# A change to a kernel

A Trainium2 kernel in raw Bass. Each change is traced through the code before it is run; then its result is given, and at the end why.

## The inputs

From the reference program:

~~~python
D_MODEL = 1024
BATCH = 1
SEQ = 512
DEPTH = 2
CHUNK = 64
N_MIXERS = 2
EPS = 1e-6
A_HEADS = 16
A_HEAD_DIM = 64
A_KV_HEADS = 2
A_GROUP = A_HEADS // A_KV_HEADS
A_WINDOW = 128
A_WINDOW_CHUNKS = A_WINDOW // CHUNK
ROPE_THETA = 500000.0
ROPE_DIM = A_HEAD_DIM // 4
A_Q_COLS = A_HEADS * A_HEAD_DIM
A_KV_COLS = A_KV_HEADS * A_HEAD_DIM
A_IN_COLS = A_Q_COLS + 2 * A_KV_COLS
R_HEADS = 4
R_QK_DIM = D_MODEL // R_HEADS
R_V_DIM = 2 * D_MODEL // R_HEADS
R_ROT_BASE = 10000.0
R_QK_COLS = R_HEADS * R_QK_DIM
R_V_COLS = R_HEADS * R_V_DIM
R_IN_COLS = 2 * R_QK_COLS + 2 * R_V_COLS
D_FF = 2816
CONV_WIDTH = 3
N_A_LAYERS = (DEPTH + 1) // 2
N_B_LAYERS = DEPTH // 2
kernel_name = "hybrid_swa_sink_retention_convffn"
_drawn_inputs = setup_inputs
def setup_inputs(seed: int = 0) -> dict:
    key = jax.random.key(seed)
    ks = jax.random.split(key, 14)
    f32 = jnp.float32
    def w(k, shape, fan_in):
        return jax.random.normal(k, shape, f32) * (fan_in ** -0.5)
    return {
        "x": jax.random.normal(ks[0], (BATCH, SEQ, D_MODEL), f32),
        "norm1_g": 1.0 + 0.02 * jax.random.normal(ks[1], (DEPTH, D_MODEL), f32),
        "norm2_g": 1.0 + 0.02 * jax.random.normal(ks[2], (DEPTH, D_MODEL), f32),
        "attn_w_qkv": w(ks[3], (N_A_LAYERS, D_MODEL, A_IN_COLS), D_MODEL),
        "attn_w_o": w(ks[4], (N_A_LAYERS, A_Q_COLS, D_MODEL), A_Q_COLS),
        "attn_q_gain": 1.0 + 0.02 * jax.random.normal(ks[5], (N_A_LAYERS, A_HEAD_DIM), f32),
        "attn_k_gain": 1.0 + 0.02 * jax.random.normal(ks[6], (N_A_LAYERS, A_HEAD_DIM), f32),
        "attn_sinks": 0.5 * jax.random.normal(ks[7], (N_A_LAYERS, A_HEADS), f32),
        "ret_w_in": w(ks[8], (N_B_LAYERS, D_MODEL, R_IN_COLS), D_MODEL),
        "ret_w_o": w(ks[9], (N_B_LAYERS, R_V_COLS, D_MODEL), R_V_COLS),
        "ffn_w_up": w(ks[10], (DEPTH, D_MODEL, 2 * D_FF), D_MODEL),
        "ffn_conv_w": w(ks[11], (DEPTH, CONV_WIDTH, 1, 2 * D_FF), CONV_WIDTH),
        "ffn_conv_b": 0.01 * jax.random.normal(ks[12], (DEPTH, 2 * D_FF), f32),
        "ffn_w_down": w(ks[13], (DEPTH, D_FF, D_MODEL), D_FF),
    }
def setup_inputs(seed=0):
    import zlib
    import numpy as np
    out = dict(_drawn_inputs(seed))
    spreads = {}
    factors = {'attn_q_gain': 8.0,
     'attn_k_gain': 8.0,
     'attn_sinks': 8.0,
     'ffn_conv_b': 4.667,
     'norm2_g': 2.923}
    for name, (base, spread) in spreads.items():
        noise = np.random.default_rng([zlib.crc32(name.encode()), seed]).standard_normal(out[name].shape)
        drawn = base * np.exp(spread * noise) if base else spread * noise
        out[name] = __import__('jax').numpy.asarray(drawn.astype(out[name].dtype))
    for name, factor in factors.items():
        out[name] = (out[name] * factor).astype(out[name].dtype)
    return out
~~~

## The kernel

This version passes the check below. Parts that the changes do not touch are left out, as marked.

~~~python
from contextlib import ExitStack
import numpy as np
import concourse.bass as bass
from concourse import mybir
F32 = mybir.dt.float32
F32R = mybir.dt.float32r
ALU = mybir.AluOpType
ACT = mybir.ActivationFunctionType
AX = mybir.AxisListType
P = 128
D = 1024
S = 512
KT = D // P
PT = S // P
EPS = 1e-6
CHUNK = 64
NCH = S // CHUNK
A_DH, A_KVH = 64, 2
A_ROT = A_DH // 4
A_SCALE = A_DH ** -0.5
ROPE_THETA = 500000.0
R_HEADS = 4
R_QK = D // R_HEADS
R_V = 2 * D // R_HEADS
R_BASE = 10000.0
RV_T = R_V // P
D_FF = 2816
FT = D_FF // P
KH = FT // 2
UW = 2048
DW = KH * P
KVC = 256
KV_ACT = 3
WARM_COLS = 256
WARM_MMS = 6
PAIR_KV = 0
PAIR_Q = 1
PAIR_WO = 3
PAIR_UP = (5, 40)
PAIR_DN = (5 + FT // 2, 40 + FT // 2)
PAIR_RET = PAIR_DN[0] + KT
assert PAIR_RET == 24 and PAIR_RET + 4 * R_HEADS == PAIR_UP[1]
C_DMAS = 6
NORM_A, NORM_F0, NORM_R, NORM_F1 = range(4)
SQ_BASE = (0, KT, 2 * KT, 3 * KT + R_HEADS * RV_T)
SQ_HEAD = 3 * KT
XE_WH, XE_WO, XE_DN0 = 0, KT, 2 * KT
XE_RO = 3 * KT
XE_DN1 = 3 * KT + R_HEADS * KT
TD_QKV = 0
TD_WO = 9
TD_UP0 = TD_WO + 12
TD_RO = TD_UP0 + FT
TD_UP1 = TD_RO + 6 * R_HEADS
ST_A, ST_F0, ST_R, ST_HEAD, ST_F1 = 0, 1, 2, 3, 3 + R_HEADS
BC_F0, BC_R, BC_HEAD, BC_F1 = 0, 1, 2, 2 + R_HEADS
def trunk(nc, xT, w_kv, w_q, w_ao, w_up0, w_dn0, w_ret, w_up1, w_dn1, gains, conv, gain_col, gain_rot, sinks,
          ident_d, rot_a, rot_r, decay, out):
    ctx = ExitStack()
    with ctx:
        def sb(name, shape, dt=F32, scope=ctx):
            return scope.enter_context(nc.sbuf_tensor(name, shape, dt))
        def sem(name):
            return ctx.enter_context(nc.semaphore(name))
# ... lines 65 to 79 left out
        rcol = sb("rcol", [P, 2, PT])
        rbc = sb("rbc", [P, 2, S])
        ps = ctx.enter_context(nc.psum_tensor("ps", [P, 8, S], F32))
# ... lines 83 to 155 left out
        w_hi_ok, w_lo_ok, w_used = sem("w_hi_ok"), sem("w_lo_ok"), sem("w_used")
        tile_done = sem("tile_done")
        h_hi_ok, h_ready = sem("h_hi_ok"), sem("h_ready")
        sq_ok, ssum_ok = sem("sq_ok"), sem("ssum_ok")
        col_done, var_ok, r_ok, bc_done, bc_ok = (sem(n) for n in ("col_done", "var_ok", "r_ok", "bc_done", "bc_ok"))
        xe_ok = sem("xe_ok")
        v_ok, ve_ok = sem("v_ok"), sem("ve_ok")
        evar_ok = sem("evar_ok")
        ksq_ok, kss_ok, kvar_ok, ks_ok, kn_ok, krot_ok = (sem(n) for n in (
# ... lines 165 to 184 left out
        def q_bank(n):
            return (4, 6, 5, 7)[n] if n < PT else 6 + n % 2
        def q_sums(eng, n):
            if n % PT < PT - 1:
                eng.wait_ge(tile_done, TD_QKV + 3 * (n // PT + 1) + n % PT + 1)
            else:
                eng.wait_ge(w_used, 2 * (n // PT + 2))
        def w_sums(eng, h, m):
            if m % 4 < 3:
                eng.wait_ge(tile_done, TD_WO + 3 * (2 * h + m // 4) + m % 4 + 1)
            else:
                eng.wait_ge(w_used, 2 * (PAIR_WO + h) + m // 4 + 1)
        def w_bank(h, m):
            return m % 4 if h else 6 + m % 2
        def score_bank(g, par):
            return 2 * (g % 2) + par
        KT_BANK, TT_BANK, PV_BANK = 2, 4, 5
        GROUPS = [(g // NCH, g % NCH) for g in range(A_KVH * NCH)]
        def kv_cols(k):
            return 1, slice(k * KVC, (k + 1) * KVC)
# ... lines 205 to 215 left out
        def _(sp):
            def load(src, pair, s, cols):
                sp.wait_ge(w_lo_ok, 2 * pair + s - 1)
                sp.dma_start(raw[:, s, 0:cols], src).then_inc(w_loaded[s], 16)
            for k in range(KT):
# ... lines 221 to 223 left out
                if k + 1 >= KV_ACT:
                    kv_load(sp, k + 1)
            sp.dma_start(raw[:, 0, 0:UW // 2], w_q[0][:, 0:UW // 2]).then_inc(q_in, 16)
            sp.dma_start(raw[:, 0, UW // 2:UW], w_q[0][:, UW // 2:UW]).then_inc(w_loaded[0], 16 * (PAIR_Q + 1))
            load(w_q[1], PAIR_Q, 1, UW)
            for s in range(2):
                load(w_q[2 + s], PAIR_Q + 1, s, UW)
            for j in range(2):
                for s in range(2):
                    load(w_ao[2 * j + s], PAIR_WO + j, s, UW)
            def rows(src, i):
                return src[bass.ds(i, 1), :, :].rearrange("o p f -> (o p) f")
            def mlp(layer, w_up, w_dn):
                with sp.Fori(0, FT // 2) as j:
                    for s in range(2):
                        load(rows(w_up, 2 * j + s), PAIR_UP[layer] + j, s, UW)
                with sp.Fori(0, KT) as j:
                    for s in range(2):
                        load(rows(w_dn, 2 * j + s), PAIR_DN[layer] + j, s, DW)
            mlp(0, w_up0, w_dn0)
            with sp.Fori(0, 4 * R_HEADS) as j:
                for s in range(2):
                    load(rows(w_ret, 2 * j + s), PAIR_RET + j, s, UW)
            mlp(1, w_up1, w_dn1)
            for m in range(KT):
                sp.wait_ge(xe_ok, XE_DN1 + m + 1)
                sp.dma_start(out[m], x[:, m, :]).then_inc(o_out, 16)
            sp.wait_ge(o_out, 16 * KT)
        @block.scalar
        def _(act):
            act.dma_start(gain[:, :, :], gains).then_inc(g_in, 16)
            for k in range(1, KV_ACT):
                kv_load(act, k)
            def split(pair, s, cols):
                act.wait_ge(w_loaded[s], 16 * (pair + 1))
                act.wait_ge(w_used, 2 * pair + s - 1)
                nc.scalar.activation(w_hi[:, s, 0:cols], raw[:, s, 0:cols], ACT.Copy).then_inc(w_hi_ok, 1)
            def hi_part(norm, m):
                nc.scalar.activation(h_hi[:, m, :], x[:, m, :], ACT.Copy,
                                     scale=gain[:, norm, m:m + 1]).then_inc(h_hi_ok, 1)
            def hi_tile(norm, m):
                hi_part(norm, m)
                square(SQ_BASE[norm], m, x[:, m, :])
            def square(base, m, src):
                n = base + m
                if not (isinstance(n, int) and n < 2):
                    act.wait_ge(ssum_ok, n - 1)
                nc.scalar.activation(sq[:, m % 2, :], src, ACT.Square).then_inc(sq_ok, 1)
            def broadcast_out(n, which, bank=7):
                act.wait_ge(bc_done, n + 1)
                nc.scalar.activation(rbc[:, which, :], ps[:, bank, :], ACT.Copy).then_inc(bc_ok, 1)
            act.wait_ge(warm_ok, 1)
            nc.scalar.activation(warm[:, :], warm[:, :], ACT.Copy)
# ... lines 277 to 292 left out
            def x_square(k):
                nc.scalar.activation(xsq[:, k, :], x[:, k, :], ACT.Square).then_inc(sq_ok, 1)
# ... lines 295 to 411 left out
            def mlp(layer, last_layer):
                up, dn = PAIR_UP[layer], PAIR_DN[layer]
                def up_pair(j, s, cols, first=False):
                    i = 2 * j + s
                    f = FT * layer + i
                    if first and s == 0:
                        broadcast_out(BC_F1 if layer else BC_F0, 0)
                    for ab in range(2):
                        act.wait_ge(u_ok, 2 * f + ab + 1)
                        c = cvec[:, layer, bass.ds(i, 1), 4 * ab + 2:4 * ab + 4].rearrange("p o f -> p (o f)")
                        nc.scalar.activation(y[:, ab, :], u[:, ab, 2:S + 2], ACT.Identity,
                                             scale=c[:, 0:1], bias=c[:, 1:2]).then_inc(yb_ok, 1)
                    split(up + j + 1, s, cols)
                    act.wait_ge(y_ok, 2 * f + 1)
                    nc.scalar.activation(y[:, 0, :], y[:, 0, :], ACT.Gelu).then_inc(ge_ok, 1)
                    act.wait_ge(gp_ok, f + 1)
                    nc.scalar.activation(g_hi[:, bass.ds(i, 1), :].rearrange("p o f -> p (o f)"), gp[:, :],
                                         ACT.Copy).then_inc(ghi_ok, 1)
                for s in range(2):
                    up_pair(0, s, UW, first=True)
                with act.Fori(1, FT // 2 - 1) as j:
                    for s in range(2):
                        up_pair(j, s, UW)
                for s in range(2):
                    up_pair(FT // 2 - 1, s, DW)
                def down(m, e, cols):
                    if cols:
                        split(dn + m + 1, 0, cols)
                    if not last_layer:
                        act.wait_ge(ssum_ok, SQ_BASE[NORM_R] + m - 1)
                        act.wait_ge(xe_ok, XE_DN0 + m + 1)
                        gv = gain[:, NORM_R, bass.ds(m, 1)]
                        nc.scalar.activation(h_hi[:, bass.ds(m, 1), :].rearrange("p o f -> p (o f)"),
                                             x[:, bass.ds(m, 1), :].rearrange("p o f -> p (o f)"), ACT.Copy,
                                             scale=gv).then_inc(h_hi_ok, 1)
                        nc.scalar.activation(sq[:, e, :], x[:, bass.ds(m, 1), :].rearrange("p o f -> p (o f)"),
                                             ACT.Square).then_inc(sq_ok, 1)
                    if cols:
                        split(dn + m + 1, 1, cols)
                with act.Fori(0, KT // 2 - 1) as j:
                    for e in range(2):
                        down(2 * j + e, e, DW)
                down(KT - 2, 0, DW)
                down(KT - 1, 1, 0 if last_layer else UW)
            mlp(0, False)
            def qkvg(h, first):
                p0 = PAIR_RET if first else PAIR_RET + 4 * h - 1
                pv = PAIR_RET + 1 if first else p0 + 2
                split(p0 + 1, 0, UW)
                rotated(h, 0)
                split(p0 + 1, 1, UW)
                rotated(h, 1)
                if not first:
                    for s in range(2):
                        split(p0 + 2, s, UW)
                split(pv + 1, 0, UW)
                act.wait_ge(w_used, 2 * pv + 2)
                for t in range(PT):
                    nc.scalar.activation(v_hi[:, t, :], ps[:, 4 + t, :], ACT.Copy,
                                         scale=rcol[:, 0, t:t + 1]).then_inc(vhi_ok, 1)
                split(pv + 1, 1, UW)
                for t in range(PT):
                    w = S - t * P
                    act.wait_ge(pf_ok, 4 * h + t + 1)
                    nc.scalar.activation(p_hi[:, t, 0:w], pf[:, t % 2, 0:w], ACT.Copy).then_inc(phi_ok, 1)
                for m in range(2):
                    gate(h, m)
                split(pv + 2, 0, UW)
                for m in range(RV_T):
                    act.wait_ge(o_done, 4 * h + m + 1)
                    square(SQ_HEAD + 4 * h, m, ps[:, m, :])
                gate(h, 2)
                broadcast_out(BC_HEAD + h, 1, bank=5)
                for m in range(2):
                    out_hi(h, m)
                gate(h, 3)
                for m in range(2, RV_T):
                    out_hi(h, m)
                split(pv + 2, 1, UW)
            def gate(h, m):
                act.wait_ge(gx_ok, 4 * h + m + 1)
                nc.scalar.activation(sg[:, m, :], sg[:, m, :], ACT.Silu).then_inc(sg_ok, 1)
            def out_hi(h, m):
                act.wait_ge(ot_ok, 4 * h + m + 1)
                nc.scalar.activation(o_hi[:, m, :], sg[:, m, :], ACT.Copy).then_inc(ohi_ok, 1)
            def rotated(h, s):
                for i in range(2):
                    act.wait_ge(rot_ok, 4 * h + 2 * s + i + 1)
                    nc.scalar.activation(qk_hi[:, 2 * s + i, :], rt[:, 2 * i, :], ACT.Copy).then_inc(qhi_ok, 1)
            act.wait_ge(w_used, 2 * PAIR_RET)
            act.dma_start(tab, rot_r).then_inc(r_in, 16)
            act.dma_start(dec[:, :, :], decay).then_inc(r_in, 16)
            broadcast_out(BC_R, 0)
            qkvg(0, True)
            with act.Fori(1, R_HEADS) as h:
                qkvg(h, False)
            for m in range(KT):
                act.wait_ge(xe_ok, XE_RO + KT * (R_HEADS - 1) + m + 1)
                hi_part(NORM_F1, m)
                square(SQ_BASE[NORM_F1], m, x[:, m, :])
# ... lines 512 to 516 left out
        def _(dve):
            def split(pair, s, cols):
                dve.wait_ge(w_hi_ok, 2 * pair + s + 1)
                nc.vector.tensor_tensor(w_lo[:, s, 0:cols], raw[:, s, 0:cols], w_hi[:, s, 0:cols].bitcast(F32),
                                        ALU.subtract).then_inc(w_lo_ok, 1)
            def lo_tile(norm, m, xm, hm, lm, g):
                dve.wait_ge(h_hi_ok, KT * norm + m + 1)
                nc.vector.scalar_tensor_tensor(lm, xm, g, hm.bitcast(F32), ALU.mult,
                                               ALU.subtract).then_inc(h_ready, 1)
            def lo_static(norm, m):
                lo_tile(norm, m, x[:, m, :], h_hi[:, m, :], h_lo[:, m, :], gain[:, norm, m:m + 1])
            def variance(n, which, width, bank=6):
                dve.wait_ge(col_done, n + 1)
                nc.vector.tensor_scalar(var[:, which, :], ps[:, bank, 0:PT], 1.0 / width, EPS, ALU.mult,
                                        ALU.add).then_inc(var_ok, 1)
            def add_tile(m, bank):
                nc.vector.tensor_tensor(x[:, m, :], ps[:, bank, :], x[:, m, :], ALU.add).then_inc(xe_ok, 1)
# ... lines 534 to 557 left out
            def x_variance():
                variance(ST_A, 0, D, bank=5)
                dve.wait_ge(var_ok, ST_A + 1)
                nc.vector.tensor_scalar(evar[:, :], var[:, 0, :], EPS, None, ALU.mult).then_inc(evar_ok, 1)
# ... lines 562 to 628 left out
            def add_half(h, m):
                w_sums(dve, h, m)
                add_tile(m, w_bank(h, m))
# ... lines 632 to 736 left out
            def mlp(layer, last_layer):
                up, dn = PAIR_UP[layer], PAIR_DN[layer]
                td = (TD_UP0, TD_UP1)[layer]
                def up_pair(j, s, cols, first=False):
                    i = 2 * j + s
                    f = FT * layer + i
                    c = cvec[:, layer, bass.ds(i, 1), :].rearrange("p o f -> p (o f)")
                    if first and s == 0:
                        variance(ST_F1 if layer else ST_F0, 0, D)
                        dve.wait_ge(cst, 4 + layer)
                        dve.wait_ge(bc_ok, (BC_F1 if layer else BC_F0) + 1)
                    dve.wait_ge(tile_done, td + i + 1)
                    nc.vector.tensor_tensor(u[:, 0, 2:S + 2], ps[:, 2 * s, :], rbc[:, 0, :], ALU.mult).then_inc(u_ok, 1)
                    dve.wait_ge(w_used, 2 * (up + j) + s + 1)
                    nc.vector.tensor_tensor(u[:, 1, 2:S + 2], ps[:, 2 * s + 1, :], rbc[:, 0, :],
                                            ALU.mult).then_inc(u_ok, 1)
                    for ab in range(2):
                        dve.wait_ge(yb_ok, 2 * f + ab + 1)
                        nc.vector.scalar_tensor_tensor(y[:, ab, :], u[:, ab, 1:S + 1], c[:, 4 * ab + 1:4 * ab + 2],
                                                       y[:, ab, :], ALU.mult, ALU.add).then_inc(y1_ok, 1)
                    for ab in range(2):
                        dve.wait_ge(y1_ok, 2 * f + ab + 1)
                        nc.vector.scalar_tensor_tensor(y[:, ab, :], u[:, ab, 0:S], c[:, 4 * ab:4 * ab + 1],
                                                       y[:, ab, :], ALU.mult, ALU.add).then_inc(y_ok, 1)
                    split(up + j + 1, s, cols)
                    dve.wait_ge(ge_ok, f + 1)
                    dve.wait_ge(y_ok, 2 * f + 2)
                    nc.vector.tensor_tensor(gp[:, :], y[:, 0, :], y[:, 1, :], ALU.mult).then_inc(gp_ok, 1)
                    dve.wait_ge(ghi_ok, f + 1)
                    gi = (slice(None), bass.ds(i, 1), slice(None))
                    nc.vector.tensor_tensor(g_lo[gi].rearrange("p o f -> p (o f)"), gp[:, :],
                                            g_hi[gi].rearrange("p o f -> p (o f)").bitcast(F32),
                                            ALU.subtract).then_inc(glo_ok, 1)
                for s in range(2):
                    up_pair(0, s, UW, first=True)
                with dve.Fori(1, FT // 2 - 1) as j:
                    for s in range(2):
                        up_pair(j, s, UW)
                for s in range(2):
                    up_pair(FT // 2 - 1, s, DW)
                def down(m, e, cols):
                    if cols:
                        split(dn + m + 1, 0, cols)
                    dve.wait_ge(w_used, 2 * (dn + m) + 2)
                    xm = x[:, bass.ds(m, 1), :].rearrange("p o f -> p (o f)")
                    nc.vector.tensor_tensor(xm, ps[:, 4 + e, :], xm, ALU.add).then_inc(xe_ok, 1)
                    if not last_layer:
                        lo_tile(NORM_R, m, xm, h_hi[:, bass.ds(m, 1), :].rearrange("p o f -> p (o f)"),
                                h_lo[:, bass.ds(m, 1), :].rearrange("p o f -> p (o f)"),
                                gain[:, NORM_R, bass.ds(m, 1)])
                    if cols:
                        split(dn + m + 1, 1, cols)
                with dve.Fori(0, KT // 2 - 1) as j:
                    for e in range(2):
                        down(2 * j + e, e, DW)
                down(KT - 2, 0, DW)
                down(KT - 1, 1, 0 if last_layer else UW)
            mlp(0, False)
            def rotary(p, s, h, first=False):
                dve.wait_ge(w_used, 2 * p + s + 1)
                if first:
                    dve.wait_ge(csr_ok, 2)
                if s == 1:
                    dve.wait_ge(qlo_ok, 4 * h + 2)
                a, b = ps[:, 4 + 2 * s, :], ps[:, 5 + 2 * s, :]
                nc.vector.tensor_tensor(rt[:, 0, :], a, csr[:, 0, :], ALU.mult)
                nc.vector.tensor_tensor(rt[:, 1, :], b, csr[:, 1, :], ALU.mult).then_inc(rt_ok, 1)
                nc.vector.tensor_tensor(rt[:, 2, :], b, csr[:, 0, :], ALU.mult)
                nc.vector.tensor_tensor(rt[:, 3, :], a, csr[:, 1, :], ALU.mult).then_inc(rt_ok, 1)
            def rotated_lo(h, s):
                for i in range(2):
                    n = 2 * s + i
                    dve.wait_ge(qhi_ok, 4 * h + n + 1)
                    nc.vector.tensor_tensor(qk_lo[:, n, :], rt[:, 2 * i, :], qk_hi[:, n, :].bitcast(F32),
                                            ALU.subtract).then_inc(qlo_ok, 1)
            def qkvg(h, first):
                p0 = PAIR_RET if first else PAIR_RET + 4 * h - 1
                pv = PAIR_RET + 1 if first else p0 + 2
                rotary(p0, 0, h, first)
# ... lines 816 to 832 left out
                def p_lo_part(t):
                    dve.wait_ge(phi_ok, 4 * h + t + 1)
                    nc.vector.tensor_tensor(p_lo[:, t, 0:S - t * P], pf[:, t % 2, 0:S - t * P],
                                            p_hi[:, t, 0:S - t * P].bitcast(F32), ALU.subtract).then_inc(plo_ok, 1)
# ... lines 837 to 846 left out
                def gate_in(m):
                    nc.vector.tensor_tensor(sg[:, m, :], ps[:, 4 + m, :], rbc[:, 0, :], ALU.mult).then_inc(gx_ok, 1)
                def normalised(m):
                    dve.wait_ge(sq_ok, SQ_HEAD + 4 * h + m + 1)
                    nc.vector.tensor_tensor(rt[:, m, :], ps[:, m, :], rbc[:, 1, :], ALU.mult).then_inc(on_ok, 1)
                def gated(m):
                    dve.wait_ge(sg_ok, 4 * h + m + 1)
                    dve.wait_ge(on_ok, 4 * h + m + 1)
                    nc.vector.tensor_tensor(sg[:, m, :], rt[:, m, :], sg[:, m, :], ALU.mult).then_inc(ot_ok, 1)
                def o_lo_part(m):
                    dve.wait_ge(ohi_ok, 4 * h + m + 1)
                    nc.vector.tensor_tensor(o_lo[:, m, :], sg[:, m, :], o_hi[:, m, :].bitcast(F32),
                                            ALU.subtract).then_inc(olo_ok, 1)
                dve.wait_ge(w_used, 2 * (pv + 1) + 1)
                for m in range(2):
                    gate_in(m)
                split(pv + 2, 0, UW)
                variance(ST_HEAD + h, 1, R_V, bank=4)
                dve.wait_ge(g_done, h + 1)
                gate_in(2)
                dve.wait_ge(bc_ok, BC_HEAD + h + 1)
                for m in range(2):
                    normalised(m)
                    gated(m)
                o_lo_part(0)
                dve.wait_ge(w_used, 2 * (pv + 1) + 2)
                gate_in(3)
                o_lo_part(1)
                normalised(2)
                gated(2)
                normalised(3)
                gated(3)
                o_lo_part(2)
                o_lo_part(3)
                split(pv + 2, 1, UW)
            def add_head(h, s, e, p):
                if e < 3:
                    dve.wait_ge(tile_done, TD_RO + 6 * h + 3 * s + e + 1)
                else:
                    dve.wait_ge(w_used, 2 * p + s + 1)
                add_tile(4 * s + e, e)
            def add_square(base, m):
# ... lines 889 to 894 left out
            dve.wait_ge(r_in, 32)
            variance(ST_R, 0, D)
            qkvg(0, True)
            with dve.Fori(1, R_HEADS) as h:
                qkvg(h, False)
            for m in range(KT):
                add_head(R_HEADS - 1, m // 4, m % 4, PAIR_UP[1] - 1)
                if m >= 1:
                    lo_static(NORM_F1, m - 1)
# ... lines 904 to 912 left out
        def _(pool):
            steps = [0]
            def step(ins):
                steps[0] += 1
                ins.then_inc(pool_step, 1)
                pool.wait_ge(pool_step, steps[0])
# ... lines 919 to 938 left out
            def add_squares(base, tiles):
                for m in range(tiles):
                    add_square(base, m)
            def inv_root(n, which):
                pool.wait_ge(var_ok, n + 1)
                nc.gpsimd.tensor_tensor(rcol[:, which, :], var[:, which, :], mhalf[:, 0:PT],
                                        ALU.pow).then_inc(r_ok, 1)
# ... lines 946 to 970 left out
            def q_root(n):
                pool.wait_ge(qvar_ok, n + 1)
                nc.gpsimd.tensor_tensor(qs[:, n % 2, :], qvar[:, n % 2, :], mhalf[:, 0:8], ALU.pow).then_inc(qs_ok, 1)
# ... lines 974 to 1038 left out
            add_squares(SQ_BASE[NORM_F0], KT)
            pool.wait_ge(w_used, 2 * PAIR_UP[0])
            nc.gpsimd.memset(u[:, :, 0:2], 0.0).then_inc(cst, 1)
            inv_root(ST_F0, 0)
            add_squares(SQ_BASE[NORM_R], KT)
            inv_root(ST_R, 0)
            pool.wait_ge(r_in, 32)
            pool.wait_ge(bc_ok, BC_R + 1)
            for i in range(2):
                nc.gpsimd.tensor_tensor(csr[:, i, :], tab[:, i, :], rbc[:, 0, :], ALU.mult).then_inc(csr_ok, 1)
            def qkvg(h, first):
                for s in range(2):
                    for i, op in ((0, ALU.subtract), (1, ALU.add)):
                        pool.wait_ge(rt_ok, 4 * h + 2 * s + i + 1)
                        nc.gpsimd.tensor_tensor(rt[:, 2 * i, :], rt[:, 2 * i, :], rt[:, 2 * i + 1, :],
                                                op).then_inc(rot_ok, 1)
                add_squares(SQ_HEAD + 4 * h, RV_T)
                inv_root(ST_HEAD + h, 1)
# ... lines 1057 to 1063 left out
        def _(pe):
            def mm3(dst, st, mv, start, stop):
                nc.tensor.matmul(dst, st[0], mv[0], start=start, stop=False)
                nc.tensor.matmul(dst, st[0], mv[1], start=False, stop=False)
                return nc.tensor.matmul(dst, st[1], mv[0], start=False, stop=stop)
            def weights(s, c0, c1):
                return w_hi[:, s, c0:c1], w_lo[:, s, c0:c1]
            def hidden(k, c0=0, c1=S):
                return h_hi[:, k, c0:c1], h_lo[:, k, c0:c1]
            def unit(pair, s):
                pe.wait_ge(w_lo_ok, 2 * pair + s + 1)
            def columns(n, squares, bank=6):
                pe.wait_ge(ssum_ok, squares)
                for t in range(PT):
                    last = nc.tensor.matmul(ps[:, bank, t:t + 1], ssum[:, t * P:(t + 1) * P], ones[:, :],
                                            start=True, stop=True)
                last.then_inc(col_done, 1)
            def broadcast(n, which, bank=7):
                pe.wait_ge(r_ok, n + 1)
                for t in range(PT):
                    last = nc.tensor.matmul(ps[:, bank, t * P:(t + 1) * P],
                                            rcol[:, which, t:t + 1].to_broadcast([P, P]), ident[:, :],
                                            start=True, stop=True)
                last.then_inc(bc_done, 1)
            pe.wait_ge(zero_ok, 1)
            for _ in range(WARM_MMS):
# ... lines 1090 to 1111 left out
            def q_part(cb, t, s):
                for half in range(2):
                    q_half(cb, t, s, half)
# ... lines 1115 to 1185 left out
            def w_part(h, m):
                for half in range(2):
                    w_half(h, m, half)
# ... lines 1189 to 1296 left out
            def mlp(layer):
                up, dn = PAIR_UP[layer], PAIR_DN[layer]
                norm = (NORM_F0, NORM_F1)[layer]
                def up_pair(j, s, first=False):
                    f = FT * layer + 2 * j + s
                    unit(up + j, s)
                    for ab in range(2):
                        if not first:
                            pe.wait_ge(u_ok, 2 * f - 3 + ab)
                        elif layer == 0:
                            pe.wait_ge(xe_ok, XE_WO + 5 + 2 * s + ab)
                        else:
                            pe.wait_ge(xe_ok, XE_RO + KT * R_HEADS - 3 + 2 * s + ab)
                        for k in range(KT):
                            if first and s == 0 and ab == 0:
                                pe.wait_ge(h_ready, KT * norm + k + 1)
                            c = (ab * KT + k) * P
                            last = mm3(ps[:, 2 * s + ab, :], weights(s, c, c + P), hidden(k), k == 0, k == KT - 1)
                            if first and s == 1 and ab == 0 and k == 3:
                                broadcast(ST_F1 if layer else ST_F0, 0)
                        last.then_inc(w_used if ab else tile_done, 1)
                        if first and s == 0 and ab == 1:
                            columns(ST_F1 if layer else ST_F0, SQ_BASE[norm] + KT)
                for s in range(2):
                    up_pair(0, s, first=True)
                with pe.Fori(1, FT // 2) as j:
                    for s in range(2):
                        up_pair(j, s)
                xe = (XE_DN0, XE_DN1)[layer]
                def down(m, e, wait_g=False):
                    if not (isinstance(m, int) and m < 2):
                        pe.wait_ge(xe_ok, xe + m - 1)
                    for s in range(2):
                        unit(dn + m, s)
                        for k11 in range(KH):
                            k = KH * s + k11
                            if wait_g and (k11 == 0 or k >= FT - 2):
                                pe.wait_ge(glo_ok, FT * layer + (KH if s == 0 else max(k + 1, FT - 2)))
                            last = mm3(ps[:, 4 + e, :], weights(s, k11 * P, (k11 + 1) * P),
                                       (g_hi[:, k, :], g_lo[:, k, :]), k == 0, k == FT - 1)
                        last.then_inc(w_used, 1)
                for e in range(2):
                    down(e, e, wait_g=(e == 0))
                with pe.Fori(1, KT // 2) as j:
                    for e in range(2):
                        down(2 * j + e, e)
            mlp(0)
            def qkvg(h, first):
                p0 = PAIR_RET if first else PAIR_RET + 4 * h - 1
                for s in range(2):
                    unit(p0, s)
                    for e in range(2):
                        if not first:
                            pe.wait_ge(gx_ok, 4 * (h - 1) + 2 * s + e + 1)
                            if s == 0 and e == 0:
                                pe.wait_ge(var_ok, ST_HEAD + h)
                            if s == 0 and e == 1:
                                pe.wait_ge(bc_ok, BC_HEAD + h)
                        elif s == 0:
                            pe.wait_ge(xe_ok, XE_DN0 + 7 + e)
                        if first and s == 1 and e == 1:
                            pe.wait_ge(bc_ok, BC_R + 1)
                        for k in range(KT):
                            if first and s == 0 and e == 0:
                                pe.wait_ge(h_ready, KT * NORM_R + k + 1)
                            last = mm3(ps[:, 4 + 2 * s + e, :], weights(s, (e * KT + k) * P, (e * KT + k + 1) * P),
                                       hidden(k), k == 0, k == KT - 1)
                        if e == 1:
                            last.then_inc(w_used, 1)
                        if first and s == 0 and e == 0:
                            columns(ST_R, SQ_BASE[NORM_R] + KT)
                        if first and s == 0 and e == 1:
                            broadcast(ST_R, 0)
                if not first:
                    project(h - 1, p0 + 1)
                pv = PAIR_RET + 1 if first else p0 + 2
# ... lines 1373 to 1391 left out
                def gate_part(m, first_k, last_k):
                    for k in range(first_k, last_k):
                        c = (m % 2 * KT + k) * P
                        done = mm3(ps[:, 4 + m, :], weights(m // 2, c, c + P), hidden(k), k == 0, k == KT - 1)
                    return done
# ... lines 1397 to 1411 left out
                pe.wait_ge(gx_ok, 4 * h + 2)
                columns(ST_HEAD + h, SQ_HEAD + 4 * (h + 1), bank=4)
                gate_part(2, 6, KT).then_inc(g_done, 1)
                gate_part(3, 0, 1)
                broadcast(ST_HEAD + h, 1, bank=5)
                gate_part(3, 1, KT).then_inc(w_used, 1)
            def project(h, p):
                def part(s, e, first_k, last_k):
                    for k in range(first_k, last_k):
                        if s == 0 and e == 0:
                            pe.wait_ge(olo_ok, 4 * h + k + 1)
                        c = (e * RV_T + k) * P
                        done = mm3(ps[:, e, :], weights(s, c, c + P), (o_hi[:, k, :], o_lo[:, k, :]),
                                   k == 0, k == RV_T - 1)
                    return done
                unit(p, 0)
                for e in range(4):
                    pe.wait_ge(on_ok, 4 * h + e + 1)
                    part(0, e, 0, 2)
                for e in range(4):
                    part(0, e, 2, RV_T).then_inc(w_used if e == 3 else tile_done, 1)
                unit(p, 1)
                for e in range(4):
                    pe.wait_ge(xe_ok, XE_RO + KT * h + e + 1)
                    part(1, e, 0, RV_T).then_inc(w_used if e == 3 else tile_done, 1)
            qkvg(0, True)
            with pe.Fori(1, R_HEADS) as h:
                qkvg(h, False)
            project(R_HEADS - 1, PAIR_UP[1] - 1)
            mlp(1)
def _tables():
    def angles(base, rot, half):
        inv = (np.float64(np.float32(base)) ** (-np.arange(half) * 2.0 / rot)).astype(np.float32)
        return (np.arange(S, dtype=np.float32)[:, None] * inv[None, :]).astype(np.float64)
    half = A_ROT // 2
    a = angles(ROPE_THETA, A_ROT, half)
    cos, sin = np.cos(a), np.sin(a)
    rot_a = np.stack([np.concatenate([cos, cos], 1), np.concatenate([-sin, sin], 1)])
    rot_a = rot_a.reshape(2, PT, P, A_ROT).transpose(2, 0, 1, 3).astype(np.float32)
    b = angles(R_BASE, R_QK, R_QK // 2)
    rot_r = np.stack([np.cos(b).T, np.sin(b).T], 1).astype(np.float32)
    lg = np.log1p(-np.power(2.0, -5.0 - np.arange(R_HEADS)))
    key, query = np.arange(P)[:, None, None], np.arange(S)[None, None, :]
    decay = np.exp(lg[None, :, None] * np.abs(query - key)) * (query // CHUNK >= key // CHUNK) * R_QK ** -0.5
    return np.eye(P, dtype=np.float32), rot_a, rot_r, decay.astype(np.float32)
def kernel(x, norm1_g, norm2_g, attn_w_qkv, attn_w_o, attn_q_gain, attn_k_gain, attn_sinks,
# ... lines 1458 to 1460 left out
    A = np.asarray
# ... lines 1462 to 1464 left out
    def moving(w, cols):
        return w.reshape(2, 4, P, cols).transpose(0, 2, 1, 3).reshape(2, P, 4 * cols)
    def stationary(w, kt, per):
        n = w.shape[1] // P
        return w.reshape(kt, P, n // per, per, P).transpose(2, 1, 3, 0, 4).reshape(n // per, P, per * kt * P)
# ... lines 1470 to 1474 left out
    for layer in range(2):
# ... lines 1476 to 1505 left out
    nc = bacc.Bacc("TRN2", target_bir_lowering=False, num_devices=1)
    args = [nc.dram_tensor(f"in_{n}", a.shape, F32, kind="ExternalInput").ap() for n, a in arrays.items()]
    out = nc.dram_tensor("out", (KT, P, S), F32, kind="ExternalOutput").ap()
    names = list(arrays)
    by = dict(zip(names, args))
    trunk(nc, by["xT"], by["w_kv"], by["w_q"], by["w_ao"], by["w_up0"], by["w_dn0"], by["w_ret"], by["w_up1"],
          by["w_dn1"], by["gains"], by["conv"], by["gain_col"], by["gain_rot"], by["sinks"], by["ident"],
          by["rot_a"], by["rot_r"], by["decay"], out)
    r = run_bass_kernel_spmd(nc, [{f"in_{n}": a for n, a in arrays.items()}], core_ids=[0])
    got = r.results[0]["out"]
    return np.ascontiguousarray(got.reshape(D, S).T).reshape(1, S, D)
~~~

## The check

Each version is built for the chip and then run in the instruction-level simulator with its race detector on. The run must end, and the outputs must be finite and agree with the reference within bounds. A version can fail by a data race, a semaphore race, a deadlock, NaN or inf, wrong values, a read of memory that it has not written, or a refusal by the build. The simulator fills memory that was never written with NaN and refuses most reads of bytes that still belong to an earlier tile. The race detector takes semaphore waits and drains, with what follows from them, as order. Queue order serves between TensorE's matmuls and transposes, except in the row-tile case below; on another engine it does not order a compute instruction's write after an earlier compute instruction's read, whatever the distance. It also counts as data races, when nothing orders them, two engines on one PSUM bank and 32-partition quadrant, reads included; two matmuls from different row tiles of one tiling mode into one bank and quadrant; and two Pool instructions in which different Q7 cores both read or both write the same 16 partitions, the cores being counted from each operand's start partition. A wait on an engine's compute instruction covers its earlier compute instructions. Most reads of SBUF or PSUM bytes last written under another tensor's name are refused, padding included.

## Change 1, to the kernel above

~~~diff
--- before.py
+++ after.py
@@ -53,9 +53,9 @@
 TD_RO = TD_UP0 + FT
 TD_UP1 = TD_RO + 6 * R_HEADS
 ST_A, ST_F0, ST_R, ST_HEAD, ST_F1 = 0, 1, 2, 3, 3 + R_HEADS
-BC_F0, BC_R, BC_HEAD, BC_F1 = 0, 1, 2, 2 + R_HEADS
+ROW_F0, ROW_R, ROW_HEAD, ROW_F1 = 0, 1, 2, 1 + R_HEADS
 def trunk(nc, xT, w_kv, w_q, w_ao, w_up0, w_dn0, w_ret, w_up1, w_dn1, gains, conv, gain_col, gain_rot, sinks,
-          ident_d, rot_a, rot_r, decay, out):
+          ident_d, rot_a, rot_r, decay, root_row, out):
     ctx = ExitStack()
     with ctx:
         def sb(name, shape, dt=F32, scope=ctx):
@@ -158,6 +158,7 @@
         h_hi_ok, h_ready = sem("h_hi_ok"), sem("h_ready")
         sq_ok, ssum_ok = sem("sq_ok"), sem("ssum_ok")
         col_done, var_ok, r_ok, bc_done, bc_ok = (sem(n) for n in ("col_done", "var_ok", "r_ok", "bc_done", "bc_ok"))
+        row_out, row_in = sem("row_out"), sem("row_in")
         xe_ok = sem("xe_ok")
         v_ok, ve_ok = sem("v_ok"), sem("ve_ok")
         evar_ok = sem("evar_ok")
@@ -233,17 +234,36 @@
                     load(w_ao[2 * j + s], PAIR_WO + j, s, UW)
             def rows(src, i):
                 return src[bass.ds(i, 1), :, :].rearrange("o p f -> (o p) f")
+            def spread(n, row, which):
+                sp.wait_ge(r_ok, n + 1)
+                sp.dma_start(root_row.rearrange("(t p) -> p t", p=P), rcol[:, which, :]).then_inc(row_out, 16)
+                sp.wait_ge(row_out, 16 * row + 16)
+                sp.dma_start(rbc[:, which, :], root_row.unsqueeze(0).to_broadcast([P, S])).then_inc(row_in, 16)
             def mlp(layer, w_up, w_dn):
-                with sp.Fori(0, FT // 2) as j:
+                for j in range(2):
+                    for s in range(2):
+                        load(w_up[2 * j + s], PAIR_UP[layer] + j, s, UW)
+                spread(ST_F1 if layer else ST_F0, ROW_F1 if layer else ROW_F0, 0)
+                with sp.Fori(2, FT // 2) as j:
                     for s in range(2):
                         load(rows(w_up, 2 * j + s), PAIR_UP[layer] + j, s, UW)
                 with sp.Fori(0, KT) as j:
                     for s in range(2):
                         load(rows(w_dn, 2 * j + s), PAIR_DN[layer] + j, s, DW)
             mlp(0, w_up0, w_dn0)
-            with sp.Fori(0, 4 * R_HEADS) as j:
+            for j in range(2):
                 for s in range(2):
-                    load(rows(w_ret, 2 * j + s), PAIR_RET + j, s, UW)
+                    load(w_ret[2 * j + s], PAIR_RET + j, s, UW)
+            spread(ST_R, ROW_R, 0)
+            for j in range(2, 4):
+                for s in range(2):
+                    load(w_ret[2 * j + s], PAIR_RET + j, s, UW)
+            with sp.Fori(0, R_HEADS - 1) as h:
+                for i in range(4):
+                    for s in range(2):
+                        load(rows(w_ret, 8 * h + 2 * (4 + i) + s), PAIR_RET + 4 * h + 4 + i, s, UW)
+                        if i == 1 and s == 0:
+                            spread(ST_HEAD + h, ROW_HEAD + h, 1)
             mlp(1, w_up1, w_dn1)
             for m in range(KT):
                 sp.wait_ge(xe_ok, XE_DN1 + m + 1)
@@ -269,8 +289,8 @@
                 if not (isinstance(n, int) and n < 2):
                     act.wait_ge(ssum_ok, n - 1)
                 nc.scalar.activation(sq[:, m % 2, :], src, ACT.Square).then_inc(sq_ok, 1)
-            def broadcast_out(n, which, bank=7):
-                act.wait_ge(bc_done, n + 1)
+            def broadcast_out(which, bank):
+                act.wait_ge(bc_done, 1)
                 nc.scalar.activation(rbc[:, which, :], ps[:, bank, :], ACT.Copy).then_inc(bc_ok, 1)
             act.wait_ge(warm_ok, 1)
             nc.scalar.activation(warm[:, :], warm[:, :], ACT.Copy)
@@ -415,13 +435,14 @@
                     i = 2 * j + s
                     f = FT * layer + i
                     if first and s == 0:
-                        broadcast_out(BC_F1 if layer else BC_F0, 0)
+                        split(up + j + 1, s, cols)
                     for ab in range(2):
                         act.wait_ge(u_ok, 2 * f + ab + 1)
                         c = cvec[:, layer, bass.ds(i, 1), 4 * ab + 2:4 * ab + 4].rearrange("p o f -> p (o f)")
                         nc.scalar.activation(y[:, ab, :], u[:, ab, 2:S + 2], ACT.Identity,
                                              scale=c[:, 0:1], bias=c[:, 1:2]).then_inc(yb_ok, 1)
-                    split(up + j + 1, s, cols)
+                    if not (first and s == 0):
+                        split(up + j + 1, s, cols)
                     act.wait_ge(y_ok, 2 * f + 1)
                     nc.scalar.activation(y[:, 0, :], y[:, 0, :], ACT.Gelu).then_inc(ge_ok, 1)
                     act.wait_ge(gp_ok, f + 1)
@@ -454,7 +475,7 @@
                 down(KT - 2, 0, DW)
                 down(KT - 1, 1, 0 if last_layer else UW)
             mlp(0, False)
-            def qkvg(h, first):
+            def qkvg(h, first, last=False):
                 p0 = PAIR_RET if first else PAIR_RET + 4 * h - 1
                 pv = PAIR_RET + 1 if first else p0 + 2
                 split(p0 + 1, 0, UW)
@@ -481,13 +502,19 @@
                     act.wait_ge(o_done, 4 * h + m + 1)
                     square(SQ_HEAD + 4 * h, m, ps[:, m, :])
                 gate(h, 2)
-                broadcast_out(BC_HEAD + h, 1, bank=5)
-                for m in range(2):
-                    out_hi(h, m)
-                gate(h, 3)
-                for m in range(2, RV_T):
-                    out_hi(h, m)
-                split(pv + 2, 1, UW)
+                if last:
+                    broadcast_out(1, bank=5)
+                    for m in range(2):
+                        out_hi(h, m)
+                    gate(h, 3)
+                    for m in range(2, RV_T):
+                        out_hi(h, m)
+                    split(pv + 2, 1, UW)
+                else:
+                    split(pv + 2, 1, UW)
+                    gate(h, 3)
+                    for m in range(RV_T):
+                        out_hi(h, m)
             def gate(h, m):
                 act.wait_ge(gx_ok, 4 * h + m + 1)
                 nc.scalar.activation(sg[:, m, :], sg[:, m, :], ACT.Silu).then_inc(sg_ok, 1)
@@ -501,10 +528,10 @@
             act.wait_ge(w_used, 2 * PAIR_RET)
             act.dma_start(tab, rot_r).then_inc(r_in, 16)
             act.dma_start(dec[:, :, :], decay).then_inc(r_in, 16)
-            broadcast_out(BC_R, 0)
             qkvg(0, True)
-            with act.Fori(1, R_HEADS) as h:
+            with act.Fori(1, R_HEADS - 1) as h:
                 qkvg(h, False)
+            qkvg(R_HEADS - 1, False, True)
             for m in range(KT):
                 act.wait_ge(xe_ok, XE_RO + KT * (R_HEADS - 1) + m + 1)
                 hi_part(NORM_F1, m)
@@ -743,8 +770,9 @@
                     c = cvec[:, layer, bass.ds(i, 1), :].rearrange("p o f -> p (o f)")
                     if first and s == 0:
                         variance(ST_F1 if layer else ST_F0, 0, D)
+                        split(up + j + 1, s, cols)
                         dve.wait_ge(cst, 4 + layer)
-                        dve.wait_ge(bc_ok, (BC_F1 if layer else BC_F0) + 1)
+                        dve.wait_ge(row_in, 16 * (ROW_F1 if layer else ROW_F0) + 16)
                     dve.wait_ge(tile_done, td + i + 1)
                     nc.vector.tensor_tensor(u[:, 0, 2:S + 2], ps[:, 2 * s, :], rbc[:, 0, :], ALU.mult).then_inc(u_ok, 1)
                     dve.wait_ge(w_used, 2 * (up + j) + s + 1)
@@ -758,7 +786,8 @@
                         dve.wait_ge(y1_ok, 2 * f + ab + 1)
                         nc.vector.scalar_tensor_tensor(y[:, ab, :], u[:, ab, 0:S], c[:, 4 * ab:4 * ab + 1],
                                                        y[:, ab, :], ALU.mult, ALU.add).then_inc(y_ok, 1)
-                    split(up + j + 1, s, cols)
+                    if not (first and s == 0):
+                        split(up + j + 1, s, cols)
                     dve.wait_ge(ge_ok, f + 1)
                     dve.wait_ge(y_ok, 2 * f + 2)
                     nc.vector.tensor_tensor(gp[:, :], y[:, 0, :], y[:, 1, :], ALU.mult).then_inc(gp_ok, 1)
@@ -809,7 +838,7 @@
                     dve.wait_ge(qhi_ok, 4 * h + n + 1)
                     nc.vector.tensor_tensor(qk_lo[:, n, :], rt[:, 2 * i, :], qk_hi[:, n, :].bitcast(F32),
                                             ALU.subtract).then_inc(qlo_ok, 1)
-            def qkvg(h, first):
+            def qkvg(h, first, last=False):
                 p0 = PAIR_RET if first else PAIR_RET + 4 * h - 1
                 pv = PAIR_RET + 1 if first else p0 + 2
                 rotary(p0, 0, h, first)
@@ -864,21 +893,38 @@
                 variance(ST_HEAD + h, 1, R_V, bank=4)
                 dve.wait_ge(g_done, h + 1)
                 gate_in(2)
-                dve.wait_ge(bc_ok, BC_HEAD + h + 1)
-                for m in range(2):
-                    normalised(m)
-                    gated(m)
-                o_lo_part(0)
-                dve.wait_ge(w_used, 2 * (pv + 1) + 2)
-                gate_in(3)
-                o_lo_part(1)
-                normalised(2)
-                gated(2)
-                normalised(3)
-                gated(3)
-                o_lo_part(2)
-                o_lo_part(3)
-                split(pv + 2, 1, UW)
+                if last:
+                    dve.wait_ge(bc_ok, 1)
+                    for m in range(2):
+                        normalised(m)
+                        gated(m)
+                    o_lo_part(0)
+                    dve.wait_ge(w_used, 2 * (pv + 1) + 2)
+                    gate_in(3)
+                    o_lo_part(1)
+                    for m in range(2, RV_T):
+                        normalised(m)
+                        gated(m)
+                    o_lo_part(2)
+                    o_lo_part(3)
+                    split(pv + 2, 1, UW)
+                else:
+                    dve.wait_ge(w_used, 2 * (pv + 1) + 2)
+                    gate_in(3)
+                    dve.wait_ge(row_in, 16 * (ROW_HEAD + h) + 16)
+                    normalised(0)
+                    gated(0)
+                    split(pv + 2, 1, UW)
+                    normalised(1)
+                    gated(1)
+                    o_lo_part(0)
+                    normalised(2)
+                    gated(2)
+                    o_lo_part(1)
+                    normalised(3)
+                    gated(3)
+                    o_lo_part(2)
+                    o_lo_part(3)
             def add_head(h, s, e, p):
                 if e < 3:
                     dve.wait_ge(tile_done, TD_RO + 6 * h + 3 * s + e + 1)
@@ -895,8 +941,9 @@
             dve.wait_ge(r_in, 32)
             variance(ST_R, 0, D)
             qkvg(0, True)
-            with dve.Fori(1, R_HEADS) as h:
+            with dve.Fori(1, R_HEADS - 1) as h:
                 qkvg(h, False)
+            qkvg(R_HEADS - 1, False, True)
             for m in range(KT):
                 add_head(R_HEADS - 1, m // 4, m % 4, PAIR_UP[1] - 1)
                 if m >= 1:
@@ -1043,7 +1090,7 @@
             add_squares(SQ_BASE[NORM_R], KT)
             inv_root(ST_R, 0)
             pool.wait_ge(r_in, 32)
-            pool.wait_ge(bc_ok, BC_R + 1)
+            pool.wait_ge(row_in, 16 * ROW_R + 16)
             for i in range(2):
                 nc.gpsimd.tensor_tensor(csr[:, i, :], tab[:, i, :], rbc[:, 0, :], ALU.mult).then_inc(csr_ok, 1)
             def qkvg(h, first):
@@ -1078,7 +1125,7 @@
                     last = nc.tensor.matmul(ps[:, bank, t:t + 1], ssum[:, t * P:(t + 1) * P], ones[:, :],
                                             start=True, stop=True)
                 last.then_inc(col_done, 1)
-            def broadcast(n, which, bank=7):
+            def broadcast(n, which, bank):
                 pe.wait_ge(r_ok, n + 1)
                 for t in range(PT):
                     last = nc.tensor.matmul(ps[:, bank, t * P:(t + 1) * P],
@@ -1312,8 +1359,6 @@
                                 pe.wait_ge(h_ready, KT * norm + k + 1)
                             c = (ab * KT + k) * P
                             last = mm3(ps[:, 2 * s + ab, :], weights(s, c, c + P), hidden(k), k == 0, k == KT - 1)
-                            if first and s == 1 and ab == 0 and k == 3:
-                                broadcast(ST_F1 if layer else ST_F0, 0)
                         last.then_inc(w_used if ab else tile_done, 1)
                         if first and s == 0 and ab == 1:
                             columns(ST_F1 if layer else ST_F0, SQ_BASE[norm] + KT)
@@ -1341,7 +1386,7 @@
                     for e in range(2):
                         down(2 * j + e, e)
             mlp(0)
-            def qkvg(h, first):
+            def qkvg(h, first, last=False):
                 p0 = PAIR_RET if first else PAIR_RET + 4 * h - 1
                 for s in range(2):
                     unit(p0, s)
@@ -1350,12 +1395,8 @@
                             pe.wait_ge(gx_ok, 4 * (h - 1) + 2 * s + e + 1)
                             if s == 0 and e == 0:
                                 pe.wait_ge(var_ok, ST_HEAD + h)
-                            if s == 0 and e == 1:
-                                pe.wait_ge(bc_ok, BC_HEAD + h)
                         elif s == 0:
                             pe.wait_ge(xe_ok, XE_DN0 + 7 + e)
-                        if first and s == 1 and e == 1:
-                            pe.wait_ge(bc_ok, BC_R + 1)
                         for k in range(KT):
                             if first and s == 0 and e == 0:
                                 pe.wait_ge(h_ready, KT * NORM_R + k + 1)
@@ -1365,8 +1406,6 @@
                             last.then_inc(w_used, 1)
                         if first and s == 0 and e == 0:
                             columns(ST_R, SQ_BASE[NORM_R] + KT)
-                        if first and s == 0 and e == 1:
-                            broadcast(ST_R, 0)
                 if not first:
                     project(h - 1, p0 + 1)
                 pv = PAIR_RET + 1 if first else p0 + 2
@@ -1412,9 +1451,12 @@
                 pe.wait_ge(gx_ok, 4 * h + 2)
                 columns(ST_HEAD + h, SQ_HEAD + 4 * (h + 1), bank=4)
                 gate_part(2, 6, KT).then_inc(g_done, 1)
-                gate_part(3, 0, 1)
-                broadcast(ST_HEAD + h, 1, bank=5)
-                gate_part(3, 1, KT).then_inc(w_used, 1)
+                if last:
+                    gate_part(3, 0, 1)
+                    broadcast(ST_HEAD + h, 1, bank=5)
+                    gate_part(3, 1, KT).then_inc(w_used, 1)
+                else:
+                    gate_part(3, 0, KT).then_inc(w_used, 1)
             def project(h, p):
                 def part(s, e, first_k, last_k):
                     for k in range(first_k, last_k):
@@ -1435,8 +1477,9 @@
                     pe.wait_ge(xe_ok, XE_RO + KT * h + e + 1)
                     part(1, e, 0, RV_T).then_inc(w_used if e == 3 else tile_done, 1)
             qkvg(0, True)
-            with pe.Fori(1, R_HEADS) as h:
+            with pe.Fori(1, R_HEADS - 1) as h:
                 qkvg(h, False)
+            qkvg(R_HEADS - 1, False, True)
             project(R_HEADS - 1, PAIR_UP[1] - 1)
             mlp(1)
 def _tables():
@@ -1506,11 +1549,12 @@
     nc = bacc.Bacc("TRN2", target_bir_lowering=False, num_devices=1)
     args = [nc.dram_tensor(f"in_{n}", a.shape, F32, kind="ExternalInput").ap() for n, a in arrays.items()]
     out = nc.dram_tensor("out", (KT, P, S), F32, kind="ExternalOutput").ap()
+    root_row = nc.dram_tensor("root_row", (S,), F32, kind="Internal").ap()
     names = list(arrays)
     by = dict(zip(names, args))
     trunk(nc, by["xT"], by["w_kv"], by["w_q"], by["w_ao"], by["w_up0"], by["w_dn0"], by["w_ret"], by["w_up1"],
           by["w_dn1"], by["gains"], by["conv"], by["gain_col"], by["gain_rot"], by["sinks"], by["ident"],
-          by["rot_a"], by["rot_r"], by["decay"], out)
+          by["rot_a"], by["rot_r"], by["decay"], root_row, out)
     r = run_bass_kernel_spmd(nc, [{f"in_{n}": a for n, a in arrays.items()}], core_ids=[0])
     got = r.results[0]["out"]
     return np.ascontiguousarray(got.reshape(D, S).T).reshape(1, S, D)
~~~

### Trace

**1. Hunks in order.**
- Constants: ROW_F0=0, ROW_R=1, ROW_HEAD=2, ROW_F1=5. The new argument `root_row` is a 512-element DRAM tensor.
- New semaphores are `row_out` and `row_in`.
- SP: `spread` sends rcol to root_row, then root_row to rbc by DMA. Weight loads are regrouped: two MLP pairs before spread; w_ret pairs 24, 25, spread, 26, 27, then a three-trip loop with spread at i=1, s=0.
- ACT: `broadcast_out` waits for bc_done 1 and serves only the last head. The first MLP split moves earlier. The non-last head does `split(pv + 2, 1, UW)` before `gate(h, 3)`.
- DVE: the first MLP split moves after variance. `row_in` waits replace `bc_ok`. The head tail is reordered.
- Pool: csr waits for row_in 32.
- PE: broadcasts for F0, F1, R and heads 0 to 2 go, with the bc_ok waits. The last head keeps bank 5.
- Head 3 is peeled from the ACT, DVE and PE loops. The host allocates root_row.

**2. Row numbering.** The spreads run F0 (row 0), R (row 1), heads 0, 1, 2 (rows 2, 3, 4), F1 (row 5). row_in reaches 16, 32, 48, 64, 80, 96. F1 waits for 16*5+16=96, which matches. The r_ok waits are n+1: F0 2, R 3, heads 4, 5, 6, F1 8. Head 3's root takes r_ok to 7 without a spread, so these agree.

**3. Can the second DMA read root_row too early, or the next write overtake its reader?** `sp.wait_ge(row_out, 16 * row + 16)` stands between the two DMAs. The Trainium skill's DMA page requires the full completion count for a dependent DMA, and this wait is for the full count. The next root_row write waits for r_ok. For R, DVE passed row_in 16 before `variance(ST_R, 0, D)`, so var_ok and r_ok carry that order. For head 0, Pool waited for row_in 32. For later heads and F1, DVE waited for the previous row_in before the next variance. Only one spread is in flight, so counts cannot mix.

**4. rbc reuse.** Slot 0 for R follows the MLP's DVE reads through variance, var_ok and r_ok. DVE sees the new row through `csr_ok` 2, which Pool raises after row_in 32. Slot 1 for head h follows head h-1's `normalised` reads by the same chain. The ACT write in head 3 follows bc_done, whose PE instruction waited for r_ok 7. No unordered access arises here.

**5. F0 and F1 moved splits.** For layer 0, SP loads pair 6 at w_lo_ok 11 and 12, both reached by pair 5's splits. ACT `split(6,0)` needs w_used 11, PE's first s=0 completion, which does not need rbc. SP then reaches spread. The columns output lies in bank 6 while the following up matmuls use banks 2, 3 and later 0 to 3, so no early overwrite follows there.

**6. What did the removed R broadcast order on PE?** Trace `qkvg(0, True)`, p0=24:
- s=0, e=0 writes bank 4, then `columns(ST_R, SQ_BASE[NORM_R] + KT)` writes bank 6, columns 0:4, and increments col_done.
- s=0, e=1 waits for xe_ok XE_DN0+8=24 and writes bank 5.
- Formerly `broadcast(ST_R, 0)` came next. Its `pe.wait_ge(r_ok, n + 1)` required Pool's root, hence var_ok, hence the end of DVE's bank 6 read. It is deleted.
- s=1: `unit(p0, s)` waits for w_lo_ok 50.
- s=1, e=0 immediately writes `ps[:, 4 + 2 * s + e, :]`, bank 6, all 512 columns, start at k=0.

DVE reads this bank in `variance(ST_R, 0, D)`: `ps[:, bank, 0:PT]` with bank=6, after col_done.

**7. Does another wait close that pair?** w_lo_ok 50 is `split(24, 1)`, made in `down(KT - 1, 1, ... UW)`, since dn+m+1=16+7+1=24. That precedes variance(ST_R) in DVE order, so it covers nothing later. xe_ok 24 is also from that down call. The h_ready waits happen only at s=0, e=0 and name the MLP's hidden parts. The var_ok wait is under `if not first`. PE's code over this interval is printed in full, and no wait names var_ok, r_ok or row_in. Nothing orders DVE's read before PE's overwrite. The 24 matmuls into bank 5 give time but no happens-before edge. These are the same bytes, bank 6 columns 0:4, so this is a data race independent of bank-collision timing. A slow Activation table load makes DVE wait for `r_in` 32 first, which can widen the window.

**8. Head loops.** For h=1, removal of bc_ok on bank 5 is harmless: nobody broadcasts into bank 5 in head 0, and gx_ok 2 covers DVE's gate_in(1). Bank 4's variance read is covered by var_ok ST_HEAD+1=4. Head 3's retained broadcast is bc_done 1 and bc_ok 1, and both waits agree.

**9. Can SP reach head 0's spread?** Load order after pair 27: load(28,0) waits for 2*28-1=55, load(28,1) for 56, load(29,0) for 57, and only then spread, because `if i == 1 and s == 0`. In DVE head 0, pv=25; `split(pv + 2, 0, UW)` is pair 27, s=0 and gives w_lo_ok 55. DVE next passes gate_in(3) and waits for row_in 48. Its `split(27,1)`, count 56, comes after that wait and after normalised(0). SP stands at 56 with row_in at 32. Each waits for the other. This is a second fault, a deadlock in head 0. Since split(28,0) belongs to head 1, count 57 is also out of reach.

**10. Operands.** rcol to root_row moves [128,4] in 4-byte pieces between SBUF and DRAM; the broadcast back has a repeated source, which the Trainium skill's DMA page allows, and its destination names each element once. Both are plain fp32 on SP. Loop rows end at 8*2+2*7+1=31, inside 32.

**11. Left-out lines.** Parts of DVE and PE `qkvg` are not printed. They lie after PE's s=1 write on PE, and the ordering wait must be on PE before it, so they cannot close step 7.

**12. Weighing.** Two faults stand. The bank 6 race at ST_R is met first, in the opening matmuls of retention: an unordered DVE read and PE overwrite on every schedule. The SP/DVE cycle in head 0 lies later in the run and would stop it if the race were not reported beforehand. The forecast is a data race on PSUM bank 6, with the deadlock as the alternative.

Verdict before the run: it fails with a data race (chance of passing: 2 in 100).

### Result

The version was refused by the build.

~~~text
ValueError: Your last dimension for root_row ap.ap=[[1, 128], [128, 4]] isn't contiguous! This results in O(n) DMAs for 1 element each. Fix or silence with `dma_start(..., allow_slow_non_contiguous=True)` or `with nc.allow_non_contiguous_dma(reason=...)`, which add [1, 1] padding
  line 216, in trunk: @block.sync
  line 253, in _: mlp(0, w_up0, w_dn0)
  line 246, in mlp: spread(ST_F1 if layer else ST_F0, ROW_F1 if layer else ROW_F0, 0)
  line 239, in spread: sp.dma_start(root_row.rearrange("(t p) -> p t", p=P), rcol[:, which, :]).then_inc(row_out, 16)
~~~

## Trying a fix

The build refuses the first DMA of `spread`. Its `root_row` pattern has [step, count] pairs [1, 128] and [128, 4]: the change's `"(t p) -> p t"` steps 128 elements in the last dimension. `rcol` holds token t*128+q at partition q, column t, so in one DMA, without the exception that the message names, one side must be regrouped. A contiguous store of `rcol` in one DMA needs `(p t)` order, which lands in `rbc` as q*4+t. The `rbc` readers and head 3's writer must then share that order; reordering `columns` instead would misplace the token scales that ACT takes from `rcol` for `v_hi`.

The refusal hid two further faults: step 7's missing `var_ok` wait, and step 9's cycle. `spread` must follow load(28,0), count 55, and precede load(28,1), count 56.

~~~diff
--- before.py
+++ after.py
@@ -184,4 +184,8 @@
             "o_done", "on_ok", "ot_ok", "ohi_ok", "olo_ok", "g_done"))
         block = ctx.enter_context(nc.Block())
+        def by_tile(ap):
+            return ap.rearrange("p (t q) -> p t q", t=PT)
+        def root_tiles(which):
+            return rbc[:, which, :].rearrange("p (q t) -> p t q", t=PT)
         def q_bank(n):
             return (4, 6, 5, 7)[n] if n < PT else 6 + n % 2
@@ -237,5 +241,5 @@
             def spread(n, row, which):
                 sp.wait_ge(r_ok, n + 1)
-                sp.dma_start(root_row.rearrange("(t p) -> p t", p=P), rcol[:, which, :]).then_inc(row_out, 16)
+                sp.dma_start(root_row.rearrange("(p t) -> p t", t=PT), rcol[:, which, :]).then_inc(row_out, 16)
                 sp.wait_ge(row_out, 16 * row + 16)
                 sp.dma_start(rbc[:, which, :], root_row.unsqueeze(0).to_broadcast([P, S])).then_inc(row_in, 16)
@@ -263,5 +267,5 @@
                     for s in range(2):
                         load(rows(w_ret, 8 * h + 2 * (4 + i) + s), PAIR_RET + 4 * h + 4 + i, s, UW)
-                        if i == 1 and s == 0:
+                        if i == 0 and s == 0:
                             spread(ST_HEAD + h, ROW_HEAD + h, 1)
             mlp(1, w_up1, w_dn1)
@@ -292,5 +296,5 @@
             def broadcast_out(which, bank):
                 act.wait_ge(bc_done, 1)
-                nc.scalar.activation(rbc[:, which, :], ps[:, bank, :], ACT.Copy).then_inc(bc_ok, 1)
+                nc.scalar.activation(root_tiles(which), by_tile(ps[:, bank, :]), ACT.Copy).then_inc(bc_ok, 1)
             act.wait_ge(warm_ok, 1)
             nc.scalar.activation(warm[:, :], warm[:, :], ACT.Copy)
@@ -775,7 +779,8 @@
                         dve.wait_ge(row_in, 16 * (ROW_F1 if layer else ROW_F0) + 16)
                     dve.wait_ge(tile_done, td + i + 1)
-                    nc.vector.tensor_tensor(u[:, 0, 2:S + 2], ps[:, 2 * s, :], rbc[:, 0, :], ALU.mult).then_inc(u_ok, 1)
+                    nc.vector.tensor_tensor(by_tile(u[:, 0, 2:S + 2]), by_tile(ps[:, 2 * s, :]), root_tiles(0),
+                                            ALU.mult).then_inc(u_ok, 1)
                     dve.wait_ge(w_used, 2 * (up + j) + s + 1)
-                    nc.vector.tensor_tensor(u[:, 1, 2:S + 2], ps[:, 2 * s + 1, :], rbc[:, 0, :],
+                    nc.vector.tensor_tensor(by_tile(u[:, 1, 2:S + 2]), by_tile(ps[:, 2 * s + 1, :]), root_tiles(0),
                                             ALU.mult).then_inc(u_ok, 1)
                     for ab in range(2):
@@ -875,8 +880,10 @@
                 p_lo_part(3)
                 def gate_in(m):
-                    nc.vector.tensor_tensor(sg[:, m, :], ps[:, 4 + m, :], rbc[:, 0, :], ALU.mult).then_inc(gx_ok, 1)
+                    nc.vector.tensor_tensor(by_tile(sg[:, m, :]), by_tile(ps[:, 4 + m, :]), root_tiles(0),
+                                            ALU.mult).then_inc(gx_ok, 1)
                 def normalised(m):
                     dve.wait_ge(sq_ok, SQ_HEAD + 4 * h + m + 1)
-                    nc.vector.tensor_tensor(rt[:, m, :], ps[:, m, :], rbc[:, 1, :], ALU.mult).then_inc(on_ok, 1)
+                    nc.vector.tensor_tensor(by_tile(rt[:, m, :]), by_tile(ps[:, m, :]), root_tiles(1),
+                                            ALU.mult).then_inc(on_ok, 1)
                 def gated(m):
                     dve.wait_ge(sg_ok, 4 * h + m + 1)
@@ -1093,5 +1100,6 @@
             pool.wait_ge(row_in, 16 * ROW_R + 16)
             for i in range(2):
-                nc.gpsimd.tensor_tensor(csr[:, i, :], tab[:, i, :], rbc[:, 0, :], ALU.mult).then_inc(csr_ok, 1)
+                nc.gpsimd.tensor_tensor(by_tile(csr[:, i, :]), by_tile(tab[:, i, :]), root_tiles(0),
+                                        ALU.mult).then_inc(csr_ok, 1)
             def qkvg(h, first):
                 for s in range(2):
@@ -1398,4 +1406,6 @@
                         elif s == 0:
                             pe.wait_ge(xe_ok, XE_DN0 + 7 + e)
+                        elif e == 0:
+                            pe.wait_ge(var_ok, ST_R + 1)
                         for k in range(KT):
                             if first and s == 0 and e == 0:
~~~

Both DMAs now have contiguous last dimensions, and the views pair element q*4+t with token t*128+q, so values keep their places. `var_ok` 3 puts DVE's bank 6 read before PE's overwrite, while `spread` after load(28,0) needs only count 55, reached before DVE waits for `row_in` 48. The remaining risks are an `rbc` reader in left-out lines, which would see the wrong order, and a build limit on the three-dimensional views. A pass is likely. Chance of passing: 77 in 100.

The patched version failed with a data race.

~~~text
PsumBankConflict: PSUM bank conflict (core 0): Activation READ(ps) and the earlier PE WRITE(ps) both use PSUM bank 5, partitions 0-31, and nothing orders them: the earlier instruction is PE instruction #4021 and engine Activation is only synchronized with PE instructions through #4014. Two engines may not access one 2048-byte PSUM bank within the same 32-partition quadrant at the same time, reads included and whether or not their bytes overlap (here partitions 0-127 on PE and 0-127 on Activation): the bank is one single-ported RAM per partition and the hardware does not arbitrate. On trn2 the NEFF runs to completion and NRT reports TRAINIUM_NC_ERROR_TYPE_PSUM_COLLISION (NRT_EXEC_COMPLETED_WITH_ERR, code 1004), a colliding read can return corrupted data and a colliding Activation or DVE write is mostly dropped; measured for every pairing of a PE write, an Activation read or write and a DVE read or write in one block, clean across quadrants and across banks. Order the two with a semaphore wait, or put them on different banks. (neuron-cc's scheduler fences such pairs, in a pass concours
~~~

### A second try, on top of the first

The first fault is gone: the run gets past the build, the opening of retention and head 0. A third, hidden fault now shows. In PE's `qkvg` the change adds a parameter `last`, which the body rebinds at once by `last = mm3(...)`, so `if last:` is true in every head. Heads 0 to 2 therefore still run `broadcast`, each raising `bc_done`, and head 3's ACT passes `act.wait_ge(bc_done, 1)` on an older count. The numbers agree: three matmuls of `gate_part(3, 0, 1)` and four of `broadcast` lead from #4014, likely the `g_done` matmul that reaches ACT through `gx_ok`, to #4021, the last bank 5 write. The parameter needs a name that the body does not assign. ACT's printed `qkvg` never assigns it.

~~~diff
--- before.py
+++ after.py
@@ -1395,5 +1395,5 @@
                         down(2 * j + e, e)
             mlp(0)
-            def qkvg(h, first, last=False):
+            def qkvg(h, first, tail=False):
                 p0 = PAIR_RET if first else PAIR_RET + 4 * h - 1
                 for s in range(2):
@@ -1462,5 +1462,5 @@
                 columns(ST_HEAD + h, SQ_HEAD + 4 * (h + 1), bank=4)
                 gate_part(2, 6, KT).then_inc(g_done, 1)
-                if last:
+                if tail:
                     gate_part(3, 0, 1)
                     broadcast(ST_HEAD + h, 1, bank=5)
~~~

With `tail`, only head 3 broadcasts, so `bc_done` 1 comes from the bank 5 matmul that ACT reads, and `bc_ok` 1 orders DVE after it. Heads 0 to 2 lose PE's `r_ok` wait, but bank 4 stays covered by `var_ok` and banks 5 to 7 by `gx_ok`. The risks left are the second `mlp`, which may not have been reached yet, and a left-out line that leans on the old order. A pass is likely. Chance of passing: 87 in 100.

The patched version passed the check.

The refusal hid three further faults, not two. The pass bears out the four causes, for patches tested together: the bank 6 wait and the moved `spread` were not tried alone, and the patched version was not run on a chip. The patch cures the faults and keeps the DMA spread; PE gives up running ahead of `variance(ST_R, 0, D)`. "`spread` must follow load(28,0)" is false: it needs only `r_ok` 4, so it could also stand before that load.

## Why change 1 failed

The contiguity rule comes from the message; the Trainium skill's DMA page supplies the cost behind it: a strided last dimension lowers to one descriptor per element. Before the change PE matmuls against `ident` spread `rcol`, so no such DMA existed.

The run of the first try adds a rule: a wait for at least a count is met by whichever increments reach that count first, so head 3's wait for `bc_done` 1 says nothing about head 3's own broadcast when earlier heads have raised it.

On a chip. The build refuses this version, so no program exists and nothing reaches a chip.

The trace in hindsight. Step 10 went wrong. It called the transfer "plain fp32 on SP" and checked element size and memory, but never formed the pattern of `rearrange("(t p) -> p t", p=P)`, whose last step was visible in the printed code.

The race in steps 6 and 7 holds, though no run showed it; the patched version waits for `var_ok` there. The cycle in step 9 also holds, likewise not run; the patched version moves the spread to `i == 0`.

Step 8 is false where it says that nobody broadcasts into bank 5 in head 0 and that head 3's wait for `bc_done` 1 agrees with its broadcast; its claims about `gx_ok` 2 and bank 4 stand. The first try's run showed that the count of 1 is met early, because head 0 still broadcasts; step 1's "broadcasts for F0, F1, R and heads 0 to 2 go" fails for the heads. Step 4 leans on the same count, so its sentence about `r_ok` 7 fails too.

In step 7 the `h_ready` waits name the retention's hidden parts, `KT * NORM_R + k + 1`, which DVE makes in the MLP's `down`; they do not cover DVE's read. Its "Activation table load" can only mean the two DMAs that ACT issues, `act.dma_start(tab, rot_r)` and `act.dma_start(dec[:, :, :], decay)`, which raise `r_in` to 32. Step 12 expected the race to be met first, but the build refused the version before any run. Its "Two faults stand" is short by two: the refused DMA and the early `bc_done`.

To carry over. When a change adds a DMA, write out the [step, count] list of each operand and check that the last step is 1, or that the code states the exception which the message names. When it adds a parameter, look for an assignment to the same name in the function body before the parameter is tested.
